# A change to a kernel

A Trainium2 kernel in Tile. Each change is traced through the code before it is run; then its result is given, and at the end why.

## The inputs

From the reference program:

~~~python
D_MODEL = 2048
BATCH = 1
SEQ = 256
DEPTH = 1
CHUNK = 64
N_MIXERS = 4
D_FF = 4 * D_MODEL
NORM_EPS = 1e-6
RET_HEADS = 8
RET_DK = D_MODEL // RET_HEADS
RET_DV = 2 * D_MODEL // RET_HEADS
RET_IN = 2 * RET_HEADS * RET_DK + 2 * RET_HEADS * RET_DV
ROPE_BASE = 10000.0
GDN_HEADS = 16
GDN_DK = D_MODEL // GDN_HEADS
GDN_DV = D_MODEL // GDN_HEADS
GDN_QKV = GDN_HEADS * (2 * GDN_DK + GDN_DV)
GDN_IN = GDN_QKV + GDN_HEADS * GDN_DV + 2 * GDN_HEADS
CONV_WIDTH = 4
GLA_HEADS = 4
GLA_DK = D_MODEL // 2 // GLA_HEADS
GLA_DV = D_MODEL // GLA_HEADS
GLA_GATE_RANK = 16
GLA_TAU = 16.0
GLA_IN = 2 * GLA_HEADS * GLA_DK + 2 * GLA_HEADS * GLA_DV + GLA_GATE_RANK
LRU_WIDTH = D_MODEL
LRU_BLOCKS = 16
LRU_BLOCK = LRU_WIDTH // LRU_BLOCKS
LRU_C = 8.0
kernel_name = "interleaved_hybrid_chunk_causal_encoder"
F32 = jnp.float32
~~~

The reference program's inputs, by name, type and shape:

~~~text
x: float32 [1, 256, 2048]
norm1: float32 [1, 2048]
norm2: float32 [1, 2048]
final_norm: float32 [2048]
ret_w_in: float32 [1, 2048, 12288]
ret_gn_gain: float32 [1, 8, 512]
ret_w_out: float32 [1, 4096, 2048]
gdn_w_in: float32 [0, 2048, 8224]
gdn_conv_w: float32 [0, 4, 6144]
gdn_a_log: float32 [0, 16]
gdn_dt_bias: float32 [0, 16]
gdn_norm_gain: float32 [0, 128]
gdn_w_out: float32 [0, 2048, 2048]
gla_w_in: float32 [0, 2048, 6160]
gla_w_gate_up: float32 [0, 16, 1024]
gla_gate_bias: float32 [0, 1024]
gla_norm_gain: float32 [0, 4, 512]
gla_w_out: float32 [0, 2048, 2048]
lru_w_in: float32 [0, 2048, 4096]
lru_conv_w: float32 [0, 4, 2048]
lru_conv_b: float32 [0, 2048]
lru_w_rgate: float32 [0, 16, 128, 128]
lru_b_rgate: float32 [0, 16, 128]
lru_w_igate: float32 [0, 16, 128, 128]
lru_b_igate: float32 [0, 16, 128]
lru_lambda: float32 [0, 2048]
lru_w_out: float32 [0, 2048, 2048]
mlp_w_up: float32 [1, 2048, 8192]
mlp_w_down: float32 [1, 8192, 2048]
~~~

## The kernel

This version passes the check below.

~~~python
from contextlib import ExitStack
import numpy as np
import concourse.bass as bass
import concourse.tile as tile
from concourse import mybir
from concourse._compat import with_exitstack
F32 = mybir.dt.float32
F32R = mybir.dt.float32r
AF = mybir.ActivationFunctionType
ALU = mybir.AluOpType
PSUM = bass.MemoryType.PSUM
P = 128
T = 256
D = 2048
KT = D // P
H = 8
DK = 256
DV = 512
VT = H * DV // P
FF = 8192
CHUNK = 64
EPS = 1e-6
NB = T // P
@with_exitstack
def trunk_kernel(ctx: ExitStack, tc: tile.TileContext, io, out):
    nc = tc.nc
    cp = ctx.enter_context(tc.tile_pool(name="cp", bufs=1))
    wp = ctx.enter_context(tc.tile_pool(name="wp", bufs=3))
    ps = ctx.enter_context(tc.tile_pool(name="ps", bufs=8, space=PSUM))
    def bank(name):
        return ps.tile([P, 512], F32, tag="bank", name=name)
    def load_block(src, rows, cols):
        raw = wp.tile([P, 2048], F32, tag="raw", name="raw", bufs=3)
        nc.sync.dma_start(raw, src)
        parts = []
        for s in range(2):
            wh = wp.tile([P, 1024], F32R, tag="wh", name="wh", bufs=4)
            wl = wp.tile([P, 1024], F32R, tag="wl", name="wl", bufs=4)
            r = raw[:, s * 1024 : (s + 1) * 1024]
            nc.scalar.copy(wh, r)
            nc.vector.tensor_sub(wl, r, wh.bitcast(F32))
            for k in range(rows // 2):
                sl = slice(k * cols, (k + 1) * cols)
                parts.append((wh[:, sl], wl[:, sl]))
        return parts
    def proj_cols(src, xs, accs, fillers=()):
        for g in range(KT // 4):
            parts = load_block(src[g], 4, 512)
            for j, (wh, wl) in enumerate(parts):
                kt = 4 * g + j
                for o, acc in enumerate(accs):
                    c = slice(o * P, (o + 1) * P)
                    nc.tensor.matmul(acc[:, :T], wh[:, c], xs[:, kt, 0, :], start=(kt == 0), stop=False)
                    nc.tensor.matmul(acc[:, :T], wh[:, c], xs[:, kt, 1, :], start=False, stop=False)
                    nc.tensor.matmul(acc[:, :T], wl[:, c], xs[:, kt, 0, :], start=False, stop=(kt == KT - 1))
            for f in [f for at, f in fillers if at == g]:
                f()
    def proj_rows(blocks, per, xs, accs, nk, fillers=()):
        nc_ = len(accs[0])
        kt = 0
        for g, src in enumerate(blocks):
            parts = load_block(src, per, 2048 // per)
            for wh, wl in parts:
                for b in range(NB):
                    t = slice(b * P, (b + 1) * P)
                    for c in range(nc_):
                        n = slice(c * 512, (c + 1) * 512)
                        nc.tensor.matmul(accs[b][c], xs[:, kt, 0, t], wh[:, n], start=(kt == 0), stop=False)
                        nc.tensor.matmul(accs[b][c], xs[:, kt, 0, t], wl[:, n], start=False, stop=False)
                    for c in range(nc_):
                        n = slice(c * 512, (c + 1) * 512)
                        nc.tensor.matmul(accs[b][c], xs[:, kt, 1, t], wh[:, n], start=False, stop=(kt == nk - 1))
                kt += 1
            for f in [f for at, f in fillers if at == g]:
                f()
    xs = cp.tile([P, KT, 2, T], F32R, tag="xs", name="xs")
    ys = cp.tile([P, VT, 2, T], F32R, tag="ys", name="ys")
    norm1 = cp.tile([P, KT], F32, name="norm1")
    norm2 = cp.tile([P, KT], F32, name="norm2")
    gain = cp.tile([P, VT], F32, name="gain")
    ident = cp.tile([P, P], F32, name="ident")
    ones = cp.tile([P, P], F32, name="ones")
    nc.scalar.dma_start(norm1, io["norm1"])
    nc.vector.memset(ones, 1.0)
    mhalf = cp.tile([P, 1], F32, name="mhalf")
    nc.vector.memset(mhalf, -0.5)
    def rsqrt(r, v):
        nc.gpsimd.tensor_tensor(r, v, mhalf, op=ALU.pow)
    def split_scaled(dst, src, scale):
        nc.scalar.activation(dst[:, 0, :], src, AF.Copy, scale=scale)
        nc.vector.scalar_tensor_tensor(
            dst[:, 1, :], src, scale, dst[:, 0, :].bitcast(F32), op0=ALU.mult, op1=ALU.subtract
        )
    with tc.tile_pool(name="ap", bufs=1) as ap:
        sq = ap.tile([P, 4, T], F32, name="sq")
        sqs = ap.tile([P, T], F32, name="sqs")
        for g in range(4):
            xr = wp.tile([P, 2048], F32, tag="raw", name="xr", bufs=3)
            xr = xr[:, :1024]
            nc.sync.dma_start(xr, io["xT"][:, 4 * g : 4 * g + 4].rearrange("p k t -> p (k t)"))
            for j in range(4):
                split_scaled(xs[:, 4 * g + j], xr[:, j * T : (j + 1) * T], norm1[:, 4 * g + j : 4 * g + j + 1])
            nc.gpsimd.tensor_tensor(sq.rearrange("p k t -> p (k t)"), xr, xr, op=ALU.mult)
            for j in range(4):
                if g == 0 and j == 0:
                    nc.gpsimd.tensor_copy(sqs, sq[:, 0])
                else:
                    nc.gpsimd.tensor_add(sqs, sqs, sq[:, j])
        nc.scalar.dma_start(ident, io["ident"])
        nc.scalar.dma_start(gain, io["gain"])
        nc.scalar.dma_start(norm2, io["norm2"])
        cosr = ap.tile([P, T], F32, name="cosr")
        sinr = ap.tile([P, T], F32, name="sinr")
        dec = ap.tile([P, H, T], F32, name="dec")
        nc.scalar.dma_start(cosr, io["cos"])
        nc.scalar.dma_start(sinr, io["sin"])
        nc.scalar.dma_start(dec, io["dec"])
        rs = ap.tile([P, NB], F32, name="rs")
        ms = ap.tile([P, NB], F32, name="ms")
        rsrow = ap.tile([P, T], F32, name="rsrow")
        dg = ap.tile([P, NB, P], F32, name="dg")
        def first_norm():
            pss = bank("pss")
            for b in range(NB):
                nc.tensor.matmul(pss[:, b : b + 1], sqs[:, b * P : (b + 1) * P], ones[:, 0:1], start=True, stop=True)
            nc.vector.tensor_scalar(ms, pss[:, :NB], 1.0 / D, EPS, op0=ALU.mult, op1=ALU.add)
            for b in range(NB):
                rsqrt(rs[:, b : b + 1], ms[:, b : b + 1])
                nc.vector.tensor_scalar_mul(dg[:, b], ident, rs[:, b : b + 1])
            psr = bank("psr")
            for b in range(NB):
                nc.tensor.matmul(psr[:, b * P : (b + 1) * P], ones, dg[:, b], start=True, stop=True)
            nc.vector.tensor_copy(rsrow, psr[:, :T])
            nc.vector.tensor_mul(cosr, cosr, rsrow)
            nc.vector.tensor_mul(sinr, sinr, rsrow)
        st = {}
        def gates(h, fillers):
            acc = [[bank("acc_g")] for _ in range(NB)]
            proj_rows(io["w_g"][h], 4, xs, acc, KT, fillers)
            sg = ap.tile([P, NB, DV], F32, tag="sg", name="sg")
            for b in range(NB):
                nc.scalar.activation(sg[:, b], acc[b][0], AF.Silu, scale=rs[:, b : b + 1])
            st["sg"] = sg
        def queries(h, fillers):
            acc = [bank("acc_qk") for _ in range(4)]
            proj_cols(io["w_qk"][h], xs, acc, fillers)
            qk = ap.tile([P, 2, 2, T], F32, tag="qk", name="qk")
            for i in range(2):
                a1, a2 = acc[2 * i][:, :T], acc[2 * i + 1][:, :T]
                t = [ap.tile([P, T], F32, tag="rot", name="rot", bufs=4) for _ in range(4)]
                nc.vector.tensor_mul(t[0], a1, cosr)
                nc.vector.tensor_mul(t[1], a2, sinr)
                nc.vector.tensor_mul(t[2], a1, sinr)
                nc.vector.tensor_mul(t[3], a2, cosr)
                nc.vector.tensor_sub(qk[:, i, 0], t[0], t[1])
                nc.vector.tensor_add(qk[:, i, 1], t[2], t[3])
            st["qk"] = qk
        def values(h, fillers):
            acc = [[bank("acc_v")] for _ in range(NB)]
            proj_rows(io["w_v"][h], 4, xs, acc, KT, fillers)
            v = ap.tile([P, NB, 2, DV], F32R, tag="v", name="v")
            for b in range(NB):
                split_scaled(v[:, b], acc[b][0], rs[:, b : b + 1])
            st["v"] = v
        def scores(h):
            qk = st["qk"]
            pst = bank("pst")
            for b in range(NB):
                q = slice(b * P, T)
                to = slice(0, T) if b == 0 else slice(T, T + P)
                for i in range(2):
                    nc.tensor.matmul(
                        pst[:, to], qk[:, 1, i, b * P : (b + 1) * P], qk[:, 0, i, q], start=(i == 0), stop=(i == 1)
                    )
            sd = ap.tile([P, 384], F32, tag="sd", name="sd")
            sh = ap.tile([P, 384], F32R, tag="sh", name="sh")
            sl = ap.tile([P, 384], F32R, tag="sl", name="sl")
            nc.vector.tensor_mul(sd[:, :T], pst[:, :T], dec[:, h])
            nc.vector.tensor_mul(sd[:, T:384], pst[:, T:384], dec[:, h, :P])
            nc.scalar.copy(sh, sd)
            nc.vector.tensor_sub(sl, sd, sh.bitcast(F32))
            st["s"] = sh, sl
        def mix(h):
            sh, sl = st["s"]
            v, sg = st["v"], st["sg"]
            y = ap.tile([P, NB, DV], F32, tag="y", name="y")
            for b in range(NB):
                po = bank("po")
                terms = []
                for j in range(b + 1):
                    c = slice(b * P, (b + 1) * P) if j == 0 else slice(T, T + P)
                    terms += [(sh[:, c], v[:, j, 0]), (sh[:, c], v[:, j, 1]), (sl[:, c], v[:, j, 0])]
                for n, (s, w) in enumerate(terms):
                    nc.tensor.matmul(po, s, w, start=(n == 0), stop=(n == len(terms) - 1))
                stats = ap.tile([P, 6], F32, tag="stats", name="stats", bufs=2)
                mv = ap.tile([P, 2], F32, tag="mv", name="mv", bufs=2)
                ve = ap.tile([P, 1], F32, tag="ve", name="ve", bufs=2)
                rv = ap.tile([P, 1], F32, tag="rv", name="rv", bufs=2)
                nc.vector.bn_stats(stats, po)
                nc.vector.bn_aggr(mv, stats)
                nc.vector.tensor_scalar_add(ve, mv[:, 1:2], EPS)
                rsqrt(rv, ve)
                nc.vector.scalar_tensor_tensor(
                    y[:, b], po, mv[:, 0:1], sg[:, b], op0=ALU.subtract, op1=ALU.mult
                )
                nc.scalar.activation(y[:, b], y[:, b], AF.Copy, scale=rv)
            st["y"] = y
        def turn(h):
            y = st["y"]
            for i in range(2):
                pt = bank("pt")
                for j in range(2):
                    c = (2 * i + j) * P
                    for b in range(NB):
                        nc.tensor.transpose(pt[:, (j * NB + b) * P : (j * NB + b + 1) * P], y[:, b, c : c + P], ident)
                for j in range(2):
                    k = 4 * h + 2 * i + j
                    split_scaled(ys[:, k], pt[:, j * T : (j + 1) * T], gain[:, k : k + 1])
        for h in range(H):
            gates(h, [(1, first_norm)] if h == 0 else [(1, lambda h=h: mix(h - 1))])
            queries(h, [] if h == 0 else [(1, lambda h=h: turn(h - 1))])
            values(h, [(1, lambda h=h: scores(h))])
        acc0 = [[bank("acc_o") for _ in range(2)] for _ in range(NB)]
        proj_rows(io["w_o"][0], 2, ys, acc0, VT, [(1, lambda: mix(H - 1)), (4, lambda: turn(H - 1))])
    mp = ctx.enter_context(tc.tile_pool(name="mp", bufs=1))
    x = mp.tile([P, NB, D], F32, name="x")
    nc.gpsimd.dma_start(x, io["x"].rearrange("(b p) d -> p b d", p=P))
    x1s = cp.tile([P, KT, 2, T], F32R, tag="xs", name="x1s")
    scr = mp.tile([P, 1024], F32, name="scr")
    ss = mp.tile([P, NB, 4], F32, name="ss")
    def add_residual(acc, half):
        for b in range(NB):
            for c in range(2):
                n = slice(half * 1024 + c * 512, half * 1024 + (c + 1) * 512)
                nc.vector.tensor_add(x[:, b, n], acc[b][c], x[:, b, n])
    def sum_squares(b, half, col):
        n = slice(half * 1024, (half + 1) * 1024)
        nc.vector.tensor_tensor_reduce(
            out=scr, in0=x[:, b, n], in1=x[:, b, n], scale=1.0, scalar=0.0,
            op0=ALU.mult, op1=ALU.add, accum_out=ss[:, b, col : col + 1],
        )
    def turn_x(half):
        for i in range(4):
            pt = bank("ptx")
            k0 = half * 8 + 2 * i
            for j in range(2):
                for b in range(NB):
                    c = (k0 + j) * P
                    nc.tensor.transpose(pt[:, (j * NB + b) * P : (j * NB + b + 1) * P], x[:, b, c : c + P], ident)
            for j in range(2):
                split_scaled(x1s[:, k0 + j], pt[:, j * T : (j + 1) * T], norm2[:, k0 + j : k0 + j + 1])
        for b in range(NB):
            sum_squares(b, half, half)
    add_residual(acc0, 0)
    acc1 = [[bank("acc_o") for _ in range(2)] for _ in range(NB)]
    proj_rows(io["w_o"][1], 2, ys, acc1, VT, [(2, lambda: turn_x(0))])
    add_residual(acc1, 1)
    turn_x(1)
    rs2 = mp.tile([P, NB], F32, name="rs2")
    ms2 = mp.tile([P, NB], F32, name="ms2")
    dg2 = mp.tile([P, NB, P], F32, name="dg2")
    rsrow2 = mp.tile([P, T], F32, name="rsrow2")
    def token_scale(r, b):
        nc.vector.tensor_add(ms2[:, b : b + 1], ss[:, b, 0:1], ss[:, b, 1:2])
        nc.vector.tensor_scalar(ms2[:, b : b + 1], ms2[:, b : b + 1], 1.0 / D, EPS, op0=ALU.mult, op1=ALU.add)
        rsqrt(r[:, b : b + 1], ms2[:, b : b + 1])
    def second_norm():
        psr = bank("psr2")
        for b in range(NB):
            token_scale(rs2, b)
            nc.vector.tensor_scalar_mul(dg2[:, b], ident, rs2[:, b : b + 1])
            nc.tensor.matmul(psr[:, b * P : (b + 1) * P], ones, dg2[:, b], start=True, stop=True)
        nc.vector.tensor_copy(rsrow2, psr[:, :T])
    fnorm = mp.tile([P, D], F32, name="fnorm")
    nc.scalar.dma_start(fnorm, io["final_norm"])
    rs3 = mp.tile([P, NB], F32, name="rs3")
    for fh in range(2):
        hs = cp.tile([P, VT, 2, T], F32R, tag="ys", name="hs")
        for c in range(8):
            acc = [bank("acc_u") for _ in range(4)]
            proj_cols(io["w_up"][8 * fh + c], x1s, acc, [(1, second_norm)] if fh == 0 and c == 0 else ())
            for o in range(4):
                t = mp.tile([P, T], F32, tag="t", name="t", bufs=3)
                s = mp.tile([P, T], F32, tag="s", name="s", bufs=3)
                k = 4 * c + o
                nc.vector.scalar_tensor_tensor(t, acc[o][:, :T], 0.0, rsrow2, op0=ALU.max, op1=ALU.mult)
                nc.scalar.activation(s, t, AF.Square)
                nc.scalar.copy(hs[:, k, 0], s)
                nc.vector.tensor_sub(hs[:, k, 1], s, hs[:, k, 0].bitcast(F32))
        for half in range(2):
            acc = [[bank("acc_d") for _ in range(2)] for _ in range(NB)]
            proj_rows(io["w_down"][fh][half], 2, hs, acc, VT)
            add_residual(acc, half)
            if fh == 1:
                n = slice(half * 1024, (half + 1) * 1024)
                for b in range(NB):
                    sum_squares(b, half, half)
                    nc.vector.tensor_mul(x[:, b, n], x[:, b, n], fnorm[:, n])
    for b in range(NB):
        token_scale(rs3, b)
        nc.scalar.activation(x[:, b, :1024], x[:, b, :1024], AF.Copy, scale=rs3[:, b : b + 1])
        nc.vector.tensor_scalar_mul(x[:, b, 1024:], x[:, b, 1024:], rs3[:, b : b + 1])
        nc.sync.dma_start(out[b * P : (b + 1) * P, :], x[:, b])
def _tables():
    f = np.float32
    inv = f(10000.0) ** (-np.arange(0, DK, 2, dtype=f) / f(DK))
    ang = np.arange(T, dtype=f)[None, :] * inv.astype(f)[:, None]
    cos, sin = np.cos(ang).astype(f), np.sin(ang).astype(f)
    lg = np.log1p(-np.exp2(-5.0 - np.arange(H, dtype=np.float64)))
    j, i = np.arange(P)[:, None], np.arange(T)[None, :]
    seen = (j // CHUNK) <= (i // CHUNK)
    dist = np.abs(i - j)
    dec = np.exp(lg[None, :, None] * dist[:, None, :]) * seen[:, None, :] * DK**-0.5
    return cos, sin, np.ascontiguousarray(dec.astype(f))
def _blocks(w, rows, cols):
    k, n = w.shape
    w = w.reshape(k // (P * rows), rows, P, n // cols, cols).transpose(3, 0, 2, 1, 4)
    return np.ascontiguousarray(w).reshape(n // cols, k // (P * rows), P, rows * cols)
def kernel(**inputs):
    import concourse.bacc as bacc
    from concourse.bass_utils import run_bass_kernel_spmd
    a = {k: np.asarray(v) for k, v in inputs.items()}
    x = a["x"][0]
    w_in = a["ret_w_in"][0]
    qk, v, g = w_in[:, : 2 * D], w_in[:, 2 * D : 4 * D], w_in[:, 4 * D :]
    qk = qk.reshape(D, 2, H, DK).transpose(0, 2, 1, 3).reshape(D, 2 * D)
    w_down = a["mlp_w_down"][0].reshape(2, FF // 2, D)
    cos, sin, dec = _tables()
    def cols(u, n):
        return np.ascontiguousarray(u.reshape(n, P).T)
    arrays = {
        "x": x,
        "xT": np.ascontiguousarray(x.T.reshape(KT, P, T).transpose(1, 0, 2)),
        "norm1": cols(a["norm1"][0], KT),
        "norm2": cols(a["norm2"][0], KT),
        "gain": cols(a["ret_gn_gain"][0], VT),
        "final_norm": np.ascontiguousarray(np.broadcast_to(a["final_norm"], (P, D))),
        "w_qk": _blocks(qk, 4, 512),
        "w_v": _blocks(v, 4, 512),
        "w_g": _blocks(g, 4, 512),
        "w_o": _blocks(a["ret_w_out"][0], 2, 1024),
        "w_up": _blocks(a["mlp_w_up"][0], 4, 512),
        "w_down": np.stack([_blocks(w_down[i], 2, 1024) for i in range(2)]),
        "cos": cos,
        "sin": sin,
        "dec": dec,
        "ident": np.eye(P, dtype=np.float32),
    }
    arrays = {f"in_{k}": np.ascontiguousarray(u) for k, u in arrays.items()}
    nc = bacc.Bacc("TRN2", target_bir_lowering=False, num_devices=1)
    io = {k[3:]: nc.dram_tensor(k, u.shape, F32, kind="ExternalInput").ap() for k, u in arrays.items()}
    out = nc.dram_tensor("out", (T, D), F32, kind="ExternalOutput").ap()
    with tile.TileContext(nc) as tc:
        trunk_kernel(tc, io, out)
    r = run_bass_kernel_spmd(nc, [arrays], core_ids=[0])
    return r.results[0]["out"].reshape(1, T, D)
~~~

## The check

Each version is built for the chip and then run in the instruction-level simulator with its race detector on. The run must end, and the outputs must be finite and agree with the reference within bounds. A version can fail by a data race, a semaphore race, a deadlock, NaN or inf, wrong values, a read of memory that it has not written, or a refusal by the build. The simulator fills memory that was never written with NaN and refuses most reads of bytes that still belong to an earlier tile. Tile gives a tile its slot at its first write; tiles of one tag take their slots in the order in which the code first writes them, while other ready work may be reordered; a deadlock over slots is found when the kernel is built.

## Change 1, to the kernel above

~~~diff
--- before.py
+++ after.py
@@ -50,39 +50,52 @@
                 kt = 4 * g + j
                 for o, acc in enumerate(accs):
                     c = slice(o * P, (o + 1) * P)
-                    nc.tensor.matmul(acc[:, :T], wh[:, c], xs[:, kt, 0, :], start=(kt == 0), stop=False)
-                    nc.tensor.matmul(acc[:, :T], wh[:, c], xs[:, kt, 1, :], start=False, stop=False)
+                    both = xs[:, kt].rearrange("p a t -> p (a t)")
+                    nc.tensor.matmul(acc, wh[:, c], both, start=(kt == 0), stop=False)
                     nc.tensor.matmul(acc[:, :T], wl[:, c], xs[:, kt, 0, :], start=False, stop=(kt == KT - 1))
             for f in [f for at, f in fillers if at == g]:
                 f()
-    def proj_rows(blocks, per, xs, accs, nk, fillers=()):
-        nc_ = len(accs[0])
+    def proj_rows(blocks, per, xs, accs, nk, before=(), after=(), late=0, done=None):
+        nch = len(accs[0])
+        kept = []
+        def add(kt, wh, wl, b, cs):
+            t = slice(b * P, (b + 1) * P)
+            for c in cs:
+                n = slice(c * 512, (c + 1) * 512)
+                nc.tensor.matmul(accs[b][c], xs[:, kt, 0, t], wh[:, n], start=(kt == 0), stop=False)
+                nc.tensor.matmul(accs[b][c], xs[:, kt, 0, t], wl[:, n], start=False, stop=False)
+            for c in cs:
+                n = slice(c * 512, (c + 1) * 512)
+                nc.tensor.matmul(accs[b][c], xs[:, kt, 1, t], wh[:, n], start=False, stop=(kt == nk - 1))
         kt = 0
         for g, src in enumerate(blocks):
-            parts = load_block(src, per, 2048 // per)
-            for wh, wl in parts:
-                for b in range(NB):
-                    t = slice(b * P, (b + 1) * P)
-                    for c in range(nc_):
-                        n = slice(c * 512, (c + 1) * 512)
-                        nc.tensor.matmul(accs[b][c], xs[:, kt, 0, t], wh[:, n], start=(kt == 0), stop=False)
-                        nc.tensor.matmul(accs[b][c], xs[:, kt, 0, t], wl[:, n], start=False, stop=False)
-                    for c in range(nc_):
-                        n = slice(c * 512, (c + 1) * 512)
-                        nc.tensor.matmul(accs[b][c], xs[:, kt, 1, t], wh[:, n], start=False, stop=(kt == nk - 1))
+            for f in [f for at, f in before if at == g]:
+                f()
+            for wh, wl in load_block(src, per, 2048 // per):
+                if kt < nk - late:
+                    for b in range(NB):
+                        add(kt, wh, wl, b, range(nch))
+                else:
+                    kept.append((kt, wh, wl))
                 kt += 1
-            for f in [f for at, f in fillers if at == g]:
+            for f in [f for at, f in after if at == g]:
                 f()
+        for b in range(NB):
+            for c in range(nch):
+                for k, wh, wl in kept:
+                    add(k, wh, wl, b, [c])
+                if done:
+                    done(b, c)
     xs = cp.tile([P, KT, 2, T], F32R, tag="xs", name="xs")
-    ys = cp.tile([P, VT, 2, T], F32R, tag="ys", name="ys")
+    xr = cp.tile([P, KT, T], F32, tag="ys", name="xr", padded_shape=[P, VT * 2, T])
     norm1 = cp.tile([P, KT], F32, name="norm1")
     norm2 = cp.tile([P, KT], F32, name="norm2")
     gain = cp.tile([P, VT], F32, name="gain")
     ident = cp.tile([P, P], F32, name="ident")
     ones = cp.tile([P, P], F32, name="ones")
+    mhalf = cp.tile([P, 1], F32, name="mhalf")
     nc.scalar.dma_start(norm1, io["norm1"])
     nc.vector.memset(ones, 1.0)
-    mhalf = cp.tile([P, 1], F32, name="mhalf")
     nc.vector.memset(mhalf, -0.5)
     def rsqrt(r, v):
         nc.gpsimd.tensor_tensor(r, v, mhalf, op=ALU.pow)
@@ -94,27 +107,23 @@
     with tc.tile_pool(name="ap", bufs=1) as ap:
         sq = ap.tile([P, 4, T], F32, name="sq")
         sqs = ap.tile([P, T], F32, name="sqs")
-        for g in range(4):
-            xr = wp.tile([P, 2048], F32, tag="raw", name="xr", bufs=3)
-            xr = xr[:, :1024]
-            nc.sync.dma_start(xr, io["xT"][:, 4 * g : 4 * g + 4].rearrange("p k t -> p (k t)"))
-            for j in range(4):
-                split_scaled(xs[:, 4 * g + j], xr[:, j * T : (j + 1) * T], norm1[:, 4 * g + j : 4 * g + j + 1])
-            nc.gpsimd.tensor_tensor(sq.rearrange("p k t -> p (k t)"), xr, xr, op=ALU.mult)
+        cosr = ap.tile([P, T], F32, name="cosr")
+        sinr = ap.tile([P, T], F32, name="sinr")
+        dec = ap.tile([P, H, T], F32, name="dec")
+        def load_x(g):
+            ks = slice(4 * g, 4 * g + 4)
+            nc.sync.dma_start(xr[:, ks], io["xT"][:, ks])
+            for k in range(4 * g, 4 * g + 4):
+                split_scaled(xs[:, k], xr[:, k], norm1[:, k : k + 1])
+            nc.gpsimd.tensor_tensor(sq, xr[:, ks], xr[:, ks], op=ALU.mult)
             for j in range(4):
                 if g == 0 and j == 0:
                     nc.gpsimd.tensor_copy(sqs, sq[:, 0])
                 else:
                     nc.gpsimd.tensor_add(sqs, sqs, sq[:, j])
-        nc.scalar.dma_start(ident, io["ident"])
-        nc.scalar.dma_start(gain, io["gain"])
-        nc.scalar.dma_start(norm2, io["norm2"])
-        cosr = ap.tile([P, T], F32, name="cosr")
-        sinr = ap.tile([P, T], F32, name="sinr")
-        dec = ap.tile([P, H, T], F32, name="dec")
-        nc.scalar.dma_start(cosr, io["cos"])
-        nc.scalar.dma_start(sinr, io["sin"])
-        nc.scalar.dma_start(dec, io["dec"])
+        def load_constants():
+            for t, name in ((ident, "ident"), (gain, "gain"), (norm2, "norm2"), (cosr, "cos"), (sinr, "sin"), (dec, "dec")):
+                nc.sync.dma_start(t, io[name])
         rs = ap.tile([P, NB], F32, name="rs")
         ms = ap.tile([P, NB], F32, name="ms")
         rsrow = ap.tile([P, T], F32, name="rsrow")
@@ -134,9 +143,9 @@
             nc.vector.tensor_mul(cosr, cosr, rsrow)
             nc.vector.tensor_mul(sinr, sinr, rsrow)
         st = {}
-        def gates(h, fillers):
+        def gates(h, before, after):
             acc = [[bank("acc_g")] for _ in range(NB)]
-            proj_rows(io["w_g"][h], 4, xs, acc, KT, fillers)
+            proj_rows(io["w_g"][h], 4, xs, acc, KT, before, after)
             sg = ap.tile([P, NB, DV], F32, tag="sg", name="sg")
             for b in range(NB):
                 nc.scalar.activation(sg[:, b], acc[b][0], AF.Silu, scale=rs[:, b : b + 1])
@@ -146,7 +155,13 @@
             proj_cols(io["w_qk"][h], xs, acc, fillers)
             qk = ap.tile([P, 2, 2, T], F32, tag="qk", name="qk")
             for i in range(2):
-                a1, a2 = acc[2 * i][:, :T], acc[2 * i + 1][:, :T]
+                both = []
+                for o in (2 * i, 2 * i + 1):
+                    a = ap.tile([P, T], F32, tag="sum", name="sum", bufs=3)
+                    nc.scalar.copy(a, acc[o][:, T:])
+                    nc.vector.tensor_add(a, acc[o][:, :T], a)
+                    both.append(a)
+                a1, a2 = both
                 t = [ap.tile([P, T], F32, tag="rot", name="rot", bufs=4) for _ in range(4)]
                 nc.vector.tensor_mul(t[0], a1, cosr)
                 nc.vector.tensor_mul(t[1], a2, sinr)
@@ -157,7 +172,7 @@
             st["qk"] = qk
         def values(h, fillers):
             acc = [[bank("acc_v")] for _ in range(NB)]
-            proj_rows(io["w_v"][h], 4, xs, acc, KT, fillers)
+            proj_rows(io["w_v"][h], 4, xs, acc, KT, (), fillers)
             v = ap.tile([P, NB, 2, DV], F32R, tag="v", name="v")
             for b in range(NB):
                 split_scaled(v[:, b], acc[b][0], rs[:, b : b + 1])
@@ -217,28 +232,40 @@
                     k = 4 * h + 2 * i + j
                     split_scaled(ys[:, k], pt[:, j * T : (j + 1) * T], gain[:, k : k + 1])
         for h in range(H):
-            gates(h, [(1, first_norm)] if h == 0 else [(1, lambda h=h: mix(h - 1))])
-            queries(h, [] if h == 0 else [(1, lambda h=h: turn(h - 1))])
+            if h == 0:
+                gates(h, [(g, lambda g=g: load_x(g)) for g in range(4)], [(3, load_constants)])
+                ys = cp.tile([P, VT, 2, T], F32R, tag="ys", name="ys")
+                queries(h, [(1, first_norm)])
+            else:
+                gates(h, (), [(1, lambda h=h: mix(h - 1))])
+                queries(h, [(1, lambda h=h: turn(h - 1))])
             values(h, [(1, lambda h=h: scores(h))])
         acc0 = [[bank("acc_o") for _ in range(2)] for _ in range(NB)]
-        proj_rows(io["w_o"][0], 2, ys, acc0, VT, [(1, lambda: mix(H - 1)), (4, lambda: turn(H - 1))])
+        proj_rows(io["w_o"][0], 2, ys, acc0, VT, (), [(1, lambda: mix(H - 1)), (4, lambda: turn(H - 1))])
     mp = ctx.enter_context(tc.tile_pool(name="mp", bufs=1))
     x = mp.tile([P, NB, D], F32, name="x")
     nc.gpsimd.dma_start(x, io["x"].rearrange("(b p) d -> p b d", p=P))
     x1s = cp.tile([P, KT, 2, T], F32R, tag="xs", name="x1s")
-    scr = mp.tile([P, 1024], F32, name="scr")
+    scr = mp.tile([P, 512], F32, name="scr")
     ss = mp.tile([P, NB, 4], F32, name="ss")
-    def add_residual(acc, half):
-        for b in range(NB):
-            for c in range(2):
-                n = slice(half * 1024 + c * 512, half * 1024 + (c + 1) * 512)
-                nc.vector.tensor_add(x[:, b, n], acc[b][c], x[:, b, n])
-    def sum_squares(b, half, col):
-        n = slice(half * 1024, (half + 1) * 1024)
+    ms2 = mp.tile([P, NB], F32, name="ms2")
+    def add_residual(acc, half, b, c):
+        n = slice(half * 1024 + c * 512, half * 1024 + (c + 1) * 512)
+        nc.vector.tensor_add(x[:, b, n], acc[b][c], x[:, b, n])
+    def sum_squares(b, q):
+        n = slice(q * 512, (q + 1) * 512)
         nc.vector.tensor_tensor_reduce(
             out=scr, in0=x[:, b, n], in1=x[:, b, n], scale=1.0, scalar=0.0,
-            op0=ALU.mult, op1=ALU.add, accum_out=ss[:, b, col : col + 1],
+            op0=ALU.mult, op1=ALU.add, accum_out=ss[:, b, q : q + 1],
         )
+    def partial_sum(b):
+        m = ms2[:, b : b + 1]
+        nc.vector.tensor_scalar(m, ss[:, b, 0:1], ss[:, b, 1:2], D * EPS, op0=ALU.add, op1=ALU.add)
+        nc.vector.tensor_add(m, m, ss[:, b, 2:3])
+    def token_scale(r, b):
+        m = ms2[:, b : b + 1]
+        nc.vector.tensor_scalar(m, ss[:, b, 3:4], m, 1.0 / D, op0=ALU.add, op1=ALU.mult)
+        rsqrt(r[:, b : b + 1], m)
     def turn_x(half):
         for i in range(4):
             pt = bank("ptx")
@@ -250,30 +277,50 @@
             for j in range(2):
                 split_scaled(x1s[:, k0 + j], pt[:, j * T : (j + 1) * T], norm2[:, k0 + j : k0 + j + 1])
         for b in range(NB):
-            sum_squares(b, half, half)
-    add_residual(acc0, 0)
+            for c in range(2):
+                sum_squares(b, 2 * half + c)
+    for b in range(NB):
+        for c in range(2):
+            add_residual(acc0, 0, b, c)
     acc1 = [[bank("acc_o") for _ in range(2)] for _ in range(NB)]
-    proj_rows(io["w_o"][1], 2, ys, acc1, VT, [(2, lambda: turn_x(0))])
-    add_residual(acc1, 1)
+    proj_rows(io["w_o"][1], 2, ys, acc1, VT, (), [(2, lambda: turn_x(0))])
+    for b in range(NB):
+        for c in range(2):
+            add_residual(acc1, 1, b, c)
     turn_x(1)
     rs2 = mp.tile([P, NB], F32, name="rs2")
-    ms2 = mp.tile([P, NB], F32, name="ms2")
     dg2 = mp.tile([P, NB, P], F32, name="dg2")
     rsrow2 = mp.tile([P, T], F32, name="rsrow2")
-    def token_scale(r, b):
-        nc.vector.tensor_add(ms2[:, b : b + 1], ss[:, b, 0:1], ss[:, b, 1:2])
-        nc.vector.tensor_scalar(ms2[:, b : b + 1], ms2[:, b : b + 1], 1.0 / D, EPS, op0=ALU.mult, op1=ALU.add)
-        rsqrt(r[:, b : b + 1], ms2[:, b : b + 1])
     def second_norm():
         psr = bank("psr2")
         for b in range(NB):
+            partial_sum(b)
             token_scale(rs2, b)
             nc.vector.tensor_scalar_mul(dg2[:, b], ident, rs2[:, b : b + 1])
             nc.tensor.matmul(psr[:, b * P : (b + 1) * P], ones, dg2[:, b], start=True, stop=True)
         nc.vector.tensor_copy(rsrow2, psr[:, :T])
     fnorm = mp.tile([P, D], F32, name="fnorm")
-    nc.scalar.dma_start(fnorm, io["final_norm"])
+    nc.gpsimd.dma_start(fnorm, io["final_norm"])
     rs3 = mp.tile([P, NB], F32, name="rs3")
+    def finish(b, half, c):
+        add_residual(acc, half, b, c)
+        sum_squares(b, 2 * half + c)
+        if half == 1 and c == 0:
+            partial_sum(b)
+        if half == 1 and c == 1:
+            token_scale(rs3, b)
+        q = 2 * half + c
+        n = slice(q * 512, (q + 1) * 512)
+        nc.vector.tensor_mul(x[:, b, n], x[:, b, n], fnorm[:, n])
+        if half == 1 and c == 1:
+            r = rs3[:, b : b + 1]
+            for q in range(4):
+                n = slice(q * 512, (q + 1) * 512)
+                if q % 2:
+                    nc.scalar.activation(x[:, b, n], x[:, b, n], AF.Copy, scale=r)
+                else:
+                    nc.vector.tensor_scalar_mul(x[:, b, n], x[:, b, n], r)
+                nc.sync.dma_start(out[b * P : (b + 1) * P, n], x[:, b, n])
     for fh in range(2):
         hs = cp.tile([P, VT, 2, T], F32R, tag="ys", name="hs")
         for c in range(8):
@@ -283,24 +330,20 @@
                 t = mp.tile([P, T], F32, tag="t", name="t", bufs=3)
                 s = mp.tile([P, T], F32, tag="s", name="s", bufs=3)
                 k = 4 * c + o
-                nc.vector.scalar_tensor_tensor(t, acc[o][:, :T], 0.0, rsrow2, op0=ALU.max, op1=ALU.mult)
+                nc.scalar.copy(s, acc[o][:, T:])
+                nc.vector.tensor_add(s, acc[o][:, :T], s)
+                nc.vector.scalar_tensor_tensor(t, s, 0.0, rsrow2, op0=ALU.max, op1=ALU.mult)
                 nc.scalar.activation(s, t, AF.Square)
                 nc.scalar.copy(hs[:, k, 0], s)
                 nc.vector.tensor_sub(hs[:, k, 1], s, hs[:, k, 0].bitcast(F32))
         for half in range(2):
             acc = [[bank("acc_d") for _ in range(2)] for _ in range(NB)]
-            proj_rows(io["w_down"][fh][half], 2, hs, acc, VT)
-            add_residual(acc, half)
-            if fh == 1:
-                n = slice(half * 1024, (half + 1) * 1024)
-                for b in range(NB):
-                    sum_squares(b, half, half)
-                    nc.vector.tensor_mul(x[:, b, n], x[:, b, n], fnorm[:, n])
-    for b in range(NB):
-        token_scale(rs3, b)
-        nc.scalar.activation(x[:, b, :1024], x[:, b, :1024], AF.Copy, scale=rs3[:, b : b + 1])
-        nc.vector.tensor_scalar_mul(x[:, b, 1024:], x[:, b, 1024:], rs3[:, b : b + 1])
-        nc.sync.dma_start(out[b * P : (b + 1) * P, :], x[:, b])
+            last = fh == 1
+            proj_rows(
+                io["w_down"][fh][half], 2, hs, acc, VT,
+                late=4 if last and half == 1 else 0,
+                done=(lambda b, c: finish(b, half, c)) if last else (lambda b, c: add_residual(acc, half, b, c)),
+            )
 def _tables():
     f = np.float32
     inv = f(10000.0) ** (-np.arange(0, DK, 2, dtype=f) / f(DK))
~~~

### Trace

1. Hunks in order.
- `proj_cols`: two 256-column matmuls become one over the full `acc` bank, moving operand `xs[:, kt]` as [128, 512].
- `proj_rows`: gains `before`, `after`, `late`, `done`; holds `wh`/`wl` slots in `kept`.
- `xr` becomes a `cp` tile with tag "ys", padded; the `ys` allocation moves down; `mhalf` moves up.
- x loading becomes `load_x(g)`; six constant DMAs become `load_constants` on `nc.sync`.
- `gates`, `values`: new argument positions. `queries`: new tag "sum" (bufs=3) folds `acc[o][:, T:]` into `acc[o][:, :T]`.
- Head loop: for h=0, `load_x` before each block of `gates`, `load_constants` after block 3, `first_norm` moves into `queries(0)`.
- `scr` 512 wide, `ss` uses four columns, new `partial_sum`, `token_scale`, per-(b, c) `add_residual`.
- `fnorm` DMA moves to GpSimd; `finish` replaces the tail; up projection folds halves; `late=4` on the last call.

2. The merged matmul. Output is 512 fp32 columns, one bank. At kt=0 `start=True` covers columns 0-511: 0-255 get wh·x_hi, 256-511 get wh·x_lo. The `wl` matmul adds wl·x_hi onto 0-255, where the bits were just set. For kt=1..15 both accumulate. Does `stop` on `acc[:, :T]` alone matter? The Trainium skill, PSUM — Partial Sum Buffer, states that `last_mm` has no observable effect on hardware. `(a t)` is contiguous in `xs`, 2×256 elements. The later `nc.scalar.copy(a, acc[o][:, T:])` then `tensor_add(a, acc[o][:, :T], a)` has one PSUM input and restores the three-term sum.

3. Tag "sum", bufs=3. i=0 takes slots 0, 1; i=1 takes slot 2, then needs slot 0, freed by the two `tensor_mul` of i=0 that read `a1`, traced earlier. No cycle arises.

4. Tag "ys" shared by `xr` and `ys`. Padded size 64×256×4 = 65,536 bytes, equal to 32×2×256×4. One slot. `xr` is last read in `load_x(3)`; `ys` is first written in `turn(0)`, inside `queries(1)`. That order frees the slot in time. In `gates(0)`, block g reads `xs[:, 4g..4g+3]`, which `load_x(g)` writes as a `before` filler of the same g.

5. Moved reads in head 0: who writes `rs` before its first read? Only `first_norm` writes it: `rsqrt(rs[:, b : b + 1], ms[:, b : b + 1])`. Before the change it ran as filler `(1, first_norm)` of `gates(0)`, inside `proj_rows`, ahead of the Silu. Traced order now:
- `gates(0, ...)`: `load_x(0)`, block 0, ..., `load_x(3)`, block 3, `load_constants`. `late=0` and `done=None`, so the closing loop emits nothing.
- Still in `gates(0)`: `nc.scalar.activation(sg[:, b], acc[b][0], AF.Silu, scale=rs[:, b : b + 1])` for b=0, 1.
- `queries(0, [(1, first_norm)])`: `first_norm` is traced after block 1 of `proj_cols`.

6. Does anything else write `rs` earlier? `load_x` writes `xr`, `xs`, `sq`, `sqs`. `load_constants` writes `ident`, `gain`, `norm2`, `cosr`, `sinr`, `dec`. The two memsets write `ones` and `mhalf`. None touches `rs`. Tile derives dependencies from access history in trace order, so the Silu has no producer to wait on; the later `rsqrt` becomes a write after that read and is ordered behind it. So at the Silu `rs` has never been written. The read of `rs[:, 0:1]`, 128 partitions × 4 bytes, meets unwritten memory on every schedule. If the value is taken, the NaN fill goes through `scale` into `sg[:, 0]` and `sg[:, 1]`, then `y` in `mix(0)`, `ys[:, 0..3]`, `acc0`, `x` and all of `out`.

7. Other readers around `first_norm`. It reads `sqs` (complete after `load_x(3)`), `ident`, `cosr`, `sinr` (written by `load_constants`, traced before `queries(0)`). The rotation in `queries(0)` comes after `proj_cols` returns, so it sees the scaled `cosr`. `values(0)` reads `rs` after `first_norm`. Only the two Silu instructions of head 0 are early.

8. PSUM banks in `queries(0)`: 2 `acc_g` released by the Silu, 4 `acc_qk`, then `pss` and `psr`: at most 8 of 8, and `pss` is freed before `psr` is written.

9. `late=4`, nk=32, two kt per block, 16 blocks. kt=0..27 run at once; kt=28..31 (blocks 14, 15) are kept. Each block takes 2 `wh` and 2 `wl` tiles, so 4 of each are live against bufs=4. Block 14 reuses the slots of block 12, block 15 those of block 13, whose matmuls are traced earlier. `stop` lands at kt=31 for each (b, c). The count fits exactly.

10. Norm arithmetic. `partial_sum`: m = ss0 + ss1 + D·EPS + ss2; `token_scale`: (ss3 + m)/D = mean square + EPS. Both pointer scalars are fp32 and start at partition 0. For `second_norm`, `turn_x(0)` writes columns 0, 1 and `turn_x(1)` columns 2, 3, both traced before the up loop.

11. `finish` at fh=1. half=0 writes `ss` columns 0, 1; half=1, c=0 writes column 2, then `partial_sum`; c=1 writes column 3, then `token_scale`. Each `sum_squares` precedes the `fnorm` multiply of its quarter. `acc` and `half` are the current loop values, since `done` is called within the same trip. The four DMAs per b write disjoint 512-column ranges of `out`, covering all 2048.

12. Up projection: `s` holds the folded sum, `t` = relu(s)·`rsrow2`, then `s` = t²; these are tracked accesses on one tile pair. `rsrow2` is written by the filler at g=1 of the first call, before any `t`. The `fnorm` DMA is fp32 to fp32, legal on GpSimd. SBUF growth is 3 KiB for "sum" in `ap`, on a total near 200 KiB of about 208.

13. Weighing. One fault, certain on every schedule and early in the run: the Silu of `gates(0)` reads `rs` before `first_norm` writes it. It should show as a read of unwritten memory, or of a tile with no slot yet. A NaN surfacing in `sg` is the next most likely form, and a builder refusal of a read before any write cannot be judged from the printed lines. The forecast is failure by the unwritten read.

Verdict before the run: it reads memory that it has not written, or goes out of bounds (chance of passing: 2 in 100).

### Result

The version read memory that it had not written, or went out of bounds.

~~~text
RuntimeError: Attempt to read data for sbuf tensor rs_83 (id: 19) accessed memory that's uninitialized
~~~

## Trying a fix

Steps 5 and 6 found this fault: `rs_83` in the message is the tile `rs`, read by head 0's Silu before `first_norm` writes it. The repair must trace `first_norm` before that Silu, but after `load_x(3)` and `load_constants`, its producers.

~~~diff
--- before.py
+++ after.py
@@ -234,7 +234,7 @@
         for h in range(H):
             if h == 0:
-                gates(h, [(g, lambda g=g: load_x(g)) for g in range(4)], [(3, load_constants)])
+                gates(h, [(g, lambda g=g: load_x(g)) for g in range(4)], [(3, load_constants), (3, first_norm)])
                 ys = cp.tile([P, VT, 2, T], F32R, tag="ys", name="ys")
-                queries(h, [(1, first_norm)])
+                queries(h, [])
             else:
                 gates(h, (), [(1, lambda h=h: mix(h - 1))])
~~~

Both fillers of block 3 run in list order, so `sqs`, `ident`, `cosr` and `sinr` have producers when `first_norm` is traced, and `rs` is written before the Silu reads it. PSUM holds two `acc_g` and then `pss` or `psr` there, at most three of eight banks. The main risk is a later fault that the early stop hid, such as in the merged matmul or the kept blocks; their counts were traced as sound, so passing is likely. Chance of passing: 90 in 100.

The patched version passed the check.

The run confirms the cause and the hunks together; the patched version was not run on a chip, and no hunk was proven alone. The patch cures the fault. It gives up the move of `first_norm` into `queries(0)`: its TensorE instructions are traced before every query matmul of head 0. A direct call in `gates` just before head 0's Silu would give the same order.

## Why change 1 failed

In straight code Tile by itself orders a read behind a write only if that write is traced before it, and the simulator refuses most reads of bytes that were never written; the rule comes from the check's text and Tile's tracking of accesses. A chip would be harmed too (not run): head 0's gates would be scaled by stale SBUF bytes.

The trace in hindsight. Steps 5 and 6 decided it. The first result settles step 13's doubts: the build accepted the early read, and the simulator stopped at it before any NaN surfaced. The trace named no second fault, and none showed: `late=4` against bufs=4 and the shared "ys" slot stand unchanged in the patched version, which passed.

To carry over. When code is moved later in the trace, list every tile it writes and check that each reader that needs those values, including the epilogue of the phase it left, is still traced after it.
